# A change to a kernel

A Trainium2 kernel in raw Bass. Each change is traced through the code before it is run; then its result is given, and at the end why.

## The inputs

From the reference program:

~~~python
D_MODEL = 1024
BATCH = 1
SEQ = 1024
DEPTH = 1
D_MIX = D_MODEL
C_CONV = D_MIX // 4
C_POOL = D_MIX // 4
C_ATTN = D_MIX - C_CONV - C_POOL
DIFF_HEADS = 4
DIFF_HEAD_DIM = C_ATTN // (2 * DIFF_HEADS)
CONV_WIDTH = 31
POOL_WINDOWS = (2, 4, 8, 16)
POOL_GROUP = C_POOL // len(POOL_WINDOWS)
N_IN = 2 * C_CONV + C_POOL + 3 * C_ATTN
N_EXPERT_GROUPS = 4
EXPERTS_PER_GROUP = 4
N_EXPERTS = N_EXPERT_GROUPS * EXPERTS_PER_GROUP
D_EXPERT = D_MODEL // 4
MOE_TOP_K = 2
ATTN_BLOCK = 128
NORM_EPS = 1e-6
DEPTH_2 = 2
PLE_DIM = 256
EPS = 1e-6
MLA_HEADS = 4
MLA_Q_RANK = 384
MLA_KV_RANK = 256
MLA_NOPE = 128
MLA_ROPE = 64
MLA_V = 128
MLA_WIDTH = MLA_HEADS * MLA_V
ROPE_THETA = 10000.0
Q_BLOCK = 128
GLA_HEADS = 4
GLA_DK = 64
GLA_DV = 128
GLA_WIDTH = GLA_HEADS * GLA_DV
GLA_GATE_RANK = 16
GLA_TAU = 16.0
GLA_CHUNK = 64
D_MIX_2 = MLA_WIDTH + GLA_WIDTH
D_IN = sum(IN_SPLITS)
_drawn_inputs = setup_inputs
def setup_inputs(seed=0):
    out = dict(first_inputs(seed))
    for name, value in second_inputs(seed + 1).items():
        if name != "x":
            out[name + "_2"] = value
    return out
def setup_inputs(seed=0):
    import zlib
    import numpy as np
    out = dict(_drawn_inputs(seed))
    spreads = {}
    factors = {'conv_b': 3.333,
     'conv_ln_g': 4.686,
     'conv_ln_b': 5.549,
     'conv_pw_b': 3.004,
     'pool_scale': 4.021,
     'q_norm_g': 4.034,
     'k_norm_g': 3.552,
     'attn_sub_norm_g': 2.822,
     'router_g_b': 7.978,
     'router_e_b': 8.0,
     'ln_mix_2': 3.304,
     'mla_q_norm_2': 8.0,
     'mla_kv_norm_2': 8.0,
     'gla_b_gate_fwd_2': 4.463,
     'gla_b_gate_bwd_2': 4.271,
     'gla_out_norm_2': 6.697,
     'ple_norm_2': 8.0,
     'final_norm_2': 2.791}
    for name, (base, spread) in spreads.items():
        noise = np.random.default_rng([zlib.crc32(name.encode()), seed]).standard_normal(out[name].shape)
        drawn = base * np.exp(spread * noise) if base else spread * noise
        out[name] = __import__('jax').numpy.asarray(drawn.astype(out[name].dtype))
    for name, factor in factors.items():
        out[name] = (out[name] * factor).astype(out[name].dtype)
    return out
~~~

## The kernel

This version passes the check below. Parts that the changes do not touch are left out, as marked.

~~~python
from contextlib import ExitStack
import numpy as np
import concourse.bass as bass
from concourse import mybir
F32 = mybir.dt.float32
F32R = mybir.dt.float32r
I32 = mybir.dt.int32
U32 = mybir.dt.uint32
ALU = mybir.AluOpType
ACT = mybir.ActivationFunctionType
AX = mybir.AxisListType
ds = bass.ds
P = 128
S = 1024
D = 1024
NT = S // P
KD = D // P
HALF = 512
EPS = 1e-6
TAPS = 31
# ... lines 21 to 25 left out
PADP = 16
# ... lines 27 to 37 left out
V_AG, V_FG, V_CB, V_LG, V_LB, V_PB, V_PS, V_QG, V_KG, V_SG, V_FR, V_CW = 0, 8, 16, 18, 20, 22, 24, 26, 27, 28, 29, 37
NV1 = V_CW + 2 * TAPS
L_MIX, L_PLE, L_QN, L_KVN, L_GB, L_GO = 0, 8, 16, 19, 21, 25
# ... lines 41 to 60 left out
    def link(self, ins):
        self.n += 1
        ins.then_inc(self.semaphore, 1)
        self.eng.wait_ge(self.semaphore, self.base + self.n)
def settle(eng, semaphore):
    eng.sem_inc(semaphore, 1)
def accumulate(pe, o, pairs):
    last = len(pairs) - 1
    for i, (l, r) in enumerate(pairs):
        mm = pe.matmul(o, l, r, start=(i == 0), stop=(i == last))
    return mm
def accumulate_split(pe, o, parts, before=None):
    last = len(parts) - 1
    for i, (lh, ll, rh, rl) in enumerate(parts):
# ... lines 75 to 78 left out
        mm = pe.matmul(o, ll, rh, start=False, stop=(i == last))
    return mm
def program(nc, A, out):
    ctx = ExitStack()
    with ctx:
# ... lines 84 to 92 left out
        MIX = sb("MIX", [P, KD, S])
# ... lines 94 to 96 left out
        xn = sb("xn", [P, 2, D])
# ... lines 98 to 128 left out
        ident = sb("ident", [P, P])
        ones = sb("ones", [P, P])
        vec1 = sb("vec1", [P, NV1])
# ... lines 132 to 134 left out
        eps = sb("eps", [P, 1])
# ... lines 136 to 139 left out
        rope_w = sb("rope", [P, S + PADP])
# ... lines 141 to 147 left out
        pwb = small[:, 256:512].rearrange("p (c n) -> p c n", c=2)
        marks = sb("marks", [P, 48])
        ps = ctx.enter_context(nc.psum_tensor("ps", [P, 8, HALF], F32))
        psf = ps[:, :, :].rearrange("p b n -> p (b n)")
        def bank(b, n=HALF, at=0):
            return ps[:, b, at:at + n]
# ... lines 154 to 161 left out
        MXf = MIX[:, :, :].rearrange("p k t -> p (k t)")
# ... lines 163 to 165 left out
            return flat[:, i * S:(i + n) * S]
        u_pad = Hf[:, 0:2108].rearrange("p (c t) -> p c t", c=2)
        y_cv = Hf[:, 2108:4156].rearrange("p (c t) -> p c t", c=2)
        sq_cv = Hf[:, 0:2048].rearrange("p (c t) -> p c t", c=2)
        sig_g = Hf[:, 2108:4156].rearrange("p (c t) -> p c t", c=2)
        p_pad = Hf[:, 4156:6236].rearrange("p (c t) -> p c t", c=2)
# ... lines 172 to 178 stand in the diff
        qn = X[:, 9216:10240].rearrange("p (b n) -> p b n", b=2)
        V1 = WFf.rearrange("p (t n) -> p t n", t=NT)
        sS = [[slot(HTf, i) for i in range(3)], [slot(HTf, i) for i in (3, 4)]]
        ATb = slot(HTf, 5, 2).rearrange("p (b k q) -> p b k q", b=2, k=8)
# ... lines 183 to 188 stand in the diff
        TURNS = [sum(b // 4 + 1 for _, b in BLOCKS[:g]) for g in range(NB + 1)]
        qsum = stat[:, 0:16].rearrange("p (b g) -> p b g", b=2)
        qrs = stat[:, 16:32].rearrange("p (b g) -> p b g", b=2)
        lam4 = stat[:, 32:40]
        sm = sb("sm", [P, 4, 16])
        cpw = xn[:, 0, 512:1024].rearrange("p (k n) -> p k n", k=2)
# ... lines 195 to 233 left out
        wd = MXf[:, 0:4096].rearrange("p (b k n) -> p b k n", b=2, k=2)
# ... lines 235 to 237 left out
        in_row = slot(MXf, 6, 2).rearrange("p (c n) -> p c n", c=16)
# ... lines 239 to 241 left out
        hg = MXf[:, 4096:6144].rearrange("p (b n) -> p b n", b=2)
        hg_step = MXf[:, 4096:6144].rearrange("p (b n k) -> p b k n", b=2, k=KD)
# ... lines 244 to 253 left out
        hgT = MXf[:, 6144:8192].rearrange("p (b k n) -> p b k n", b=2, k=KD)
# ... lines 255 to 262 left out
        ks, Asum, Af, Ab = (MIX[:, i, :] for i in range(4))
# ... lines 264 to 273 left out
        sq_kv = [xn[:, 1, :], slot(X, 8)]
# ... lines 275 to 280 left out
        p_tok = [a.rearrange("p (t c) -> p t c", t=NT) for a in (slot(X, 3, 2), slot(MXf, 0, 2))]
        wpp = [a.rearrange("p (c n) -> p c n", c=2) for a in (slot(X, 5, 2), slot(MXf, 2, 2))]
# ... lines 283 to 290 left out
        kr0 = xn[64:P, 1, :]
# ... lines 292 to 319 left out
        b_w, b_ready, b_evac = sems("b_w", 3), sem("b_ready"), sems("b_evac", 2)
# ... lines 321 to 323 left out
        cv_dve, pool_d = sem("cv_dve"), sem("pool_d")
        pl_ready, pl_evac = sem("pl_ready"), sem("pl_evac")
        ln_pe, ln_dve, ln_act = sem("ln_pe"), sem("ln_dve"), sem("ln_act")
        pw_ready, pw_evac = sem("pw_ready"), sem("pw_evac")
        lam_e, padded = sem("lam_e"), sem("padded")
        pw_in = sem("pw_in")
        s_ready, s_max, s_neg, e_ready, a_ready, t_ready, at_evac, o_ready, o_cp, o_n, ot_ready, ot_evac = (
# ... lines 331 to 380 left out
        def nt_act(act, N, t, ready, stored=None, squares=None, scale=True):
            if t < NT:
# ... lines 383 to 387 left out
                act.activation(xn[:, t % 2, :] if squares is None else squares, H[:, t, :], ACT.Square, accum_out=ss[:, t:t + 1]).then_inc(n_ss, 1)
            if t >= 1 and scale:
# ... lines 390 to 393 left out
                act.activation(xn[:, (t - 1) % 2, :], H[:, t - 1, :], ACT.Copy, scale=rs[:, t - 1:t]).then_inc(n_xn, 1)
# ... lines 395 to 416 left out
        def part_hi(act, to, of):
            act.activation(to, of, ACT.Copy).then_inc(wh_ready, 1)
# ... lines 419 to 436 left out
        def ht_hi(act, t):
            act.wait_ge(n_ht, ht_ready(0, t + 1))
            ts = slice(t * P, (t + 1) * P)
            act.activation(HTr[:, :, ts], MIX[:, :, ts], ACT.Copy).then_inc(mx_hi, 1)
        def ht_lo(dve, t):
            dve.wait_ge(mx_hi, t + 1)
            ts = slice(t * P, (t + 1) * P)
            dve.tensor_tensor(MIXr[:, :, ts], MIX[:, :, ts], HTr[:, :, ts].bitcast(F32), ALU.subtract).then_inc(mx_lo, 1)
# ... lines 445 to 456 left out
        def mix1_hi(act, t):
            ts = slice(t * P, (t + 1) * P)
            act.activation(HTr[:, :, ts], MIX[:, :, ts], ACT.Copy).then_inc(mx_hi, 1)
        def mix1_lo(dve, t):
            dve.wait_ge(mx_hi, NT + t + 1)
            ts = slice(t * P, (t + 1) * P)
            dve.tensor_tensor(MIXr[:, :, ts], MIX[:, :, ts], HTr[:, :, ts].bitcast(F32), ALU.subtract).then_inc(mx_lo, 1)
# ... lines 464 to 480 left out
        def proj_piece(pe, r, i):
# ... lines 482 to 486 left out
            accumulate(pe, bank(proj_banks[r] + i % 2), [(pT[r][:, c, t * P:(t + 1) * P], wpp[r][:, c, n * HALF:(n + 1) * HALF]) for c in range(2)]).then_inc(pg_ready, 1)
        def proj_evac(act, r, i):
            t, n = i // 2, i % 2
            act.wait_ge(pg_ready, r * 2 * NT + i + 1)
            act.activation(proj[r][:, t, n * HALF:(n + 1) * HALF], bank(proj_banks[r] + i % 2), ACT.Copy).then_inc(pg_sg, 1)
# ... lines 492 to 521 left out
        def _(sp):
# ... lines 523 to 530 left out
            for u in range(6):
                c, kind = u // 3, u % 3
                if u == 3:
                    with nc.allow_non_contiguous_dma(reason="gains and biases, one value a partition"):
# ... lines 535 to 546 left out
                        sp.wait_ge(padded, 1)
                        for g in range(4):
                            r = slice(64 * (g % 2), 64 * (g % 2) + 64)
                            sp.dma_start(pwb[r, g // 2, r], A["pool_w"][0, g]).then_inc(pw_in, 16)
# ... lines 551 to 556 left out
            for b in range(3):
# ... lines 558 to 561 left out
                if b == 1:
                    sp.wait_ge(b_ready, 2)
                    sp.dma_start(cpw, A["conv_pw_w"][0].rearrange("(k p) n -> p k n", p=P)).then_inc(pw_in, 16)
# ... lines 565 to 567 left out
            sp.wait_ge(pw_ready, 4)
            sp.wait_ge(pl_ready, 4)
            for t in range(NT):
                sp.dma_start(H[:, t, :], A["x"][0, t * P:(t + 1) * P, :]).then_inc(x_in[t], 16)
            sp.wait_ge(o_ready, HEADS * NT)
# ... lines 573 to 587 left out
            with sp.Fori(0, NT // 2) as i:
                for p in range(2):
                    sp.wait_ge(n_xn, i * 2 + (NT + p + 1))
                    sp.dma_start(xn_dram[ds((i * 2 + p) * P, P), :], xn[:, p, :]).then_inc(xn_st[p], 16)
# ... lines 592 to 698 left out
        def _(pool):
# ... lines 700 to 703 left out
            pool.memset(ones[:, :], 1.0).then_inc(idready, 1)
            pool.memset(mhalf[:, :], -0.5)
            pool.memset(eps[:, :], EPS).then_inc(idready, 1)
            pool.memset(vec2[:, LAYERS, :], 0.0)
            pool.memset(pwb[:, :, :], 0.0).then_inc(padded, 1)
# ... lines 709 to 720 left out
            for c in range(2):
# ... lines 722 to 729 left out
                for lo, ww in ((0, wA), (64, wB)):
# ... lines 731 to 735 left out
                    last = pool.tensor_tensor(pp[r, 2 * PADP:W0], ww[r, 2 * PADP:W0], pp[r, 2 * PADP:W0], ALU.subtract)
                    chain.link(last)
            pool.sem_inc(pool_d, 1)
            for q in range(NB):
                o, ssq, rsq = on[:, q % 3, :], sm[:, q % 4, 8:9], sm[:, q % 4, 9:10]
                pool.wait_ge(o_cp, q + 1)
# ... lines 742 to 752 left out
            pool.wait_ge(o_ready, HEADS * NT)
# ... lines 754 to 804 left out
            def layer(L):
# ... lines 806 to 820 left out
                pool.memset(MIX[:, 2:4, :], 0.0).then_inc(z_ready, 1)
# ... lines 822 to 862 left out
        def _(act):
            with nc.allow_non_contiguous_dma(reason="a gain, one value a partition"):
                act.dma_start(vec1[:, V_AG:V_AG + 8], A["attn_norm_g"][0].rearrange("(c p) -> p c", p=P)).then_inc(ag_in, 16)
            for t in range(NT):
                nt_act(act, 0, t, lambda t: (x_in[t], 16), squares=psf[:, 6 * HALF:8 * HALF], scale=False)
# ... lines 868 to 882 left out
            act.wait_ge(padded, 3)
            for c in range(2):
                for half in range(2):
                    n = 6 * c + half
                    act.wait_ge(b_ready, n + 1)
                    act.activation(sig_g[:, c, half * HALF:(half + 1) * HALF], bank(n % 2), ACT.Sigmoid).then_inc(b_evac[n % 2], 1)
# ... lines 889 to 892 left out
                for half in range(2):
                    n = 6 * c + 4 + half
                    act.wait_ge(b_ready, n + 1)
                    act.activation(p_pad[:, c, PADP + half * HALF:PADP + (half + 1) * HALF], bank(n % 2), ACT.Copy).then_inc(b_evac[n % 2], 1)
# ... lines 897 to 900 left out
            act.activation(lam4[:, 2:4], lam4[:, 0:2], ACT.Exp).then_inc(lam_e, 1)
            for n in range(3 * NT):
                act.wait_ge(c_ready, n + 1)
                if n < 2 * NT:
# ... lines 905 to 907 left out
                    act.activation(qtok[:, n % 2, :], bank(n % 2), ACT.Copy)
                    act.activation(xn[:, n % 2, 0:HALF], bank(n % 2), ACT.Square).then_inc(c_evac, 1)
                else:
                    act.activation(V1[:, n - 2 * NT, :], bank(n % 2), ACT.Copy).then_inc(c_evac, 1)
                if n < NT:
                    c_hi(act, 1, n)
# ... lines 914 to 942 stand in the diff
                    b = BLOCKS[q][1]
                    for j in range(b // 4 + 1):
                        act.wait_ge(t_ready, TURNS[q] + j + 1)
                        if q >= 2:
                            act.wait_ge(o_ready, q - 1)
                        k = min(4, b + 1 - 4 * j)
                        act.activation(ATb[:, q % 2, 4 * j:4 * j + k, :], quads(4 + j)[:, 0:k, :], ACT.Copy).then_inc(at_evac, 1)
                if g < NB:
                    W = (BLOCKS[g][1] + 1) * P
                    for m in range(2):
                        act.wait_ge(s_neg, 2 * g + m + 1)
                        w = sS[m][g % (3 - m)][:, 0:W]
                        act.activation(w, w, ACT.Exp, bias=sm[:, g % 4, 2 + m:3 + m], accum_out=sm[:, g % 4, 4 + m:5 + m]).then_inc(e_ready, 1)
                if g >= 3:
                    q = g - 3
# ... lines 958 to 967 stand in the diff
            for t in range(3):
                mix1_hi(act, t)
            for t in range(NT):
                if t + 3 < NT:
                    mix1_hi(act, t + 3)
# ... lines 973 to 975 left out
            for half in range(2):
                act.wait_ge(rt_ready, half + 1)
                act.activation(lgT[:, half * HALF:(half + 1) * HALF], bank(half), ACT.Copy).then_inc(rt_cp, 1)
            proj_turn_evac(act, 1, 0)
            act.wait_ge(rx, 1)
            act.activation(ge, ge, ACT.Exp).then_inc(rx, 1)
            proj_turn_evac(act, 1, 1)
            act.wait_ge(rx, 3)
            act.activation(le, le, ACT.Exp).then_inc(rx, 1)
# ... lines 985 to 988 left out
            def gate_up_hi(i, o):
                p = o % 2
                act.wait_ge(m_wgu[p], i * 32 + (32 * (o // 2) + 32))
                for g in range(2):
                    act.activation(wgu_hi[:, g, :, :], wgu[:, p, g, K0:KD, :], ACT.Copy).then_inc(m_gh, 1)
            def rows_hi_of(i, o):
                act.wait_ge(m_ht, i * 2 + (o + 1))
                act.activation(hgT_hi[:, :, :], hgT[:, o % 2, K0:KD, :], ACT.Copy).then_inc(m_xh, 1)
            def down_hi(i, o):
                p = o % 2
                act.wait_ge(m_wd[p], i * 16 + (16 * (o // 2) + 16))
                for k in range(2):
                    act.activation(wd_hi[:, k, :], wd[:, p, k, :], ACT.Copy).then_inc(m_dh, 1)
            def expert_act(i, o):
                t = i * 2 + o
                if has(i, o - 1):
                    act.wait_ge(m_at, t)
                    wait_past(act, m_dn, i * 2 + (o - 1))
                    act.activation(act_hi[:, :, :], quads(4)[:, 0:2, :], ACT.Copy).then_inc(m_aT, 1)
# ... lines 1008 to 1014 left out
                if has(i, o - 1):
# ... lines 1016 to 1018 left out
                    act.activation(yb[:, p, :], psf[:, 6 * HALF:8 * HALF], ACT.Copy).then_inc(m_y, 1)
# ... lines 1020 to 1030 left out
            def rows_hi(act, L, t):
                act.wait_ge(n_ht, ht_ready(L * 2 + 2, t + 1))
                ts = slice(t * P, (t + 1) * P)
                act.activation(HTr[:, :, ts], MIX[:, :, ts], ACT.Copy).then_inc(mx_hi, 1)
# ... lines 1035 to 1038 left out
            def layer(L):
                hc = Chain(act, act_chain, L * PER)
                def unit_hi(u):
                    w, n = 1 - u % 2, UNITS[u][3]
                    act.wait_ge(u_w[u % 2], L * 16 * W_LAYER[u % 2] + 16 * W_SOFAR[u])
                    act.activation(wu_hi[:, w, :, 0:n], WF[:, w, :, 0:n], ACT.Copy).then_inc(uh_ready, 1)
# ... lines 1045 to 1051 left out
                def evac(kind, i, between=None):
                    u = UI[(kind, i)]
                    for half in range(2):
                        hs = slice(half * HALF, (half + 1) * HALF)
                        act.wait_ge(u_ready, L * 2 * NU + 2 * u + half + 1)
                        if kind == "kl":
                            for to, at, m in ((0, 0, 64), (64, 32, 32), (96, 0, 32)):
                                act.activation(krr[to:to + m, hs], ps[at:at + m, half, :], ACT.Copy)
                            act.wait_ge(lz_ready, L * 2 + 1)
                            act.activation(lr_rows[64:P, hs], ps[64:P, half, :], ACT.Copy).then_inc(lr_hi, 1)
                        if kind in ("gq", "gk"):
                            if i == 1:
                                act.wait_ge(*gla(L, "q", 1))
                            dup, scale = (q_dup, 64 ** -0.5) if kind == "gq" else (k_dup, 1.0)
                            for h in range(2):
                                for r in range(2):
                                    o = act.activation(dup[h][64 * r:64 * r + 64, hs], ps[64 * h:64 * h + 64, half, :], ACT.Copy, scale=scale)
                        if kind == "gv":
                            o = act.activation(gv[i % 2][:, hs], bank(half), ACT.Copy)
# ... lines 1071 to 1074 left out
                        if kind in ("cq", "ckv"):
# ... lines 1076 to 1079 left out
                            if (kind, i) == ("ckv", 1):
                                act.wait_ge(*gla(L, "done", 3))
                            to, sq = (c_q, sq_q) if kind == "cq" else (c_kv, sq_kv)
# ... lines 1083 to 1090 left out
                    if kind == "gv":
                        for half in range(2):
                            act.wait_ge(v_tp, L * 8 + (2 * i + half + 1))
                            act.activation(gv[i % 2][:, half * HALF:(half + 1) * HALF], bank(half), ACT.Copy).then_inc(v_ev, 1)
                def gate(h):
# ... lines 1096 to 1098 left out
                    for half in range(2):
                        hs, bias = slice(half * HALF, (half + 1) * HALF), vl[:, L_GB + h:L_GB + h + 1]
# ... lines 1101 to 1104 left out
                    act.activation(gt, gt, ACT.Ln, bias=ones[:, 0:1]).then_inc(g_act, 1)
                def exps(h):
# ... lines 1107 to 1110 left out
                    act.activation(gt, gt, ACT.Exp, scale=-1 / 16.0).then_inc(g_act, 1)
                    act.wait_ge(*gla(L, "d", h))
                    act.activation(la, la, ACT.Exp, scale=1 / 16.0).then_inc(g_act, 1)
# ... lines 1114 to 1116 left out
                    act.activation(decay, lasts, ACT.Exp, scale=1 / 16.0).then_inc(g_act, 1)
# ... lines 1118 to 1124 left out
                def square(h):
                    act.wait_ge(*gla(L, "o", h))
                    if h >= 1:
                        act.wait_ge(*gla(L, "done", h - 1))
# ... lines 1129 to 1131 left out
                def inv_rms(to, b, width, done):
# ... lines 1133 to 1135 left out
                    act.activation(to, to, ACT.Exp, scale=-0.5).then_inc(done, 1)
# ... lines 1137 to 1158 left out
                def latent_hi(i):
                    act.wait_ge(l_c, L * 2 + 1)
                    act.activation(cq_hi[:, i, :], c_q[i], ACT.Copy).then_inc(cqh_ready, 1)
                def up_hi(h):
                    act.wait_ge(uw[h % 2], L * 128 + 64 * (h // 2) + 64)
                    act.activation(uq_hi[h % 2][:, :, :], uq[h % 2], ACT.Copy).then_inc(uqh_ready, 1)
# ... lines 1165 to 1170 left out
                act.activation(kr_hi, kr, ACT.Copy).then_inc(z_ready, 1)
                assert hc.n == PER, hc.n
                def fill(f):
# ... lines 1174 to 1178 left out
                    act.activation(to, bank(f % 2), ACT.Copy).then_inc(fh_ready, 1)
                def weights_hi(i, k):
# ... lines 1181 to 1183 left out
                    act.activation(w_hi[n][:, k, :], WT[:, n, k, :], ACT.Copy).then_inc(wh_ready, 1)
                def mix_hi(t):
                    ts = slice(t * P, (t + 1) * P)
                    act.activation(HTr[:, :, ts], MIX[:, :, ts], ACT.Copy).then_inc(mx_hi, 1)
# ... lines 1188 to 1193 left out
                for g in range(STEPS):
                    if g < 4 * NT:
# ... lines 1196 to 1198 left out
                        act.activation(xn[:, g % 2, :], psf[:, (2 + 2 * (g % 2)) * HALF:(4 + 2 * (g % 2)) * HALF], ACT.Exp, scale=MLA_SCALE,
                                       bias=sm[:, g % 2, 1:2], accum_out=sm[:, g % 2, 2:3]).then_inc(a_e, 1)
# ... lines 1201 to 1205 left out
                    if 1 <= g <= 4 * NT:
# ... lines 1207 to 1210 left out
                        for i in range(2):
                            act.wait_ge(a_t[i], L * 4 * NT + q + 1)
                            act.activation(PTr[G % 2][:, 0, 4 * i:4 * i + 4, (q % 2) * P:(q % 2 + 1) * P], quads(6 + i), ACT.Copy).then_inc(pt_hi, 1)
# ... lines 1214 to 1256 left out
        def _(pe):
# ... lines 1258 to 1272 left out
            for u in range(6):
                pe.wait_ge(wl_ready, u + 1)
                for half in range(2):
                    n, hs = 2 * u + half, slice(half * HALF, (half + 1) * HALF)
                    if n >= 2:
                        pe.wait_ge(b_evac[n % 2], n // 2)
# ... lines 1279 to 1282 left out
            pe.wait_ge(b_evac[0], 6)
            pe.wait_ge(b_evac[1], 6)
            def turn(n):
# ... lines 1286 to 1288 left out
                for h in range(4):
                    tp = pe.transpose(bank(2 + n % 2, P, h * P), qn[:, n % 2, h * P:(h + 1) * P], ident[:, :])
                tp.then_inc(c_tp, 1)
            for n in range(3 * NT):
                blk, t = n // NT, n % NT
                ts = slice(t * P, (t + 1) * P)
                if t == 0 and blk < 2:
                    pe.wait_ge(wl_ready, 6 + (blk + 1) * KD)
                if n >= 2:
                    pe.wait_ge(c_evac, n - 1)
                accumulate_split(pe, bank(n % 2), [(HTr[:, k, ts], MIXr[:, k, ts], wc_hi[blk][:, k, :], WTr[:, blk % 2, k, :]) for k in range(KD)],
# ... lines 1300 to 1325 stand in the diff
                    W = (b + 1) * P
                    if g >= 1:
                        pe.wait_ge(s_max, 2 * g)
                    for j in range((W + HALF - 1) // HALF):
                        w = min(HALF, W - j * HALF)
                        for m in range(2):
                            r = slice(64 * m, 64 * m + 64)
                            mm = pe.matmul(bank(2 * m + j, w), qT[r, h, b * P:(b + 1) * P], kT[r, h, j * HALF:j * HALF + w], start=True, stop=True)
                    mm.then_inc(s_ready, 1)
                if 2 <= g < NB + 2:
                    q = g - 2
                    b = BLOCKS[q][1]
                    pe.wait_ge(a_ready, q + 1)
                    if q >= 1:
                        pe.wait_ge(at_evac, TURNS[q])
                    for j in range(b // 4 + 1):
                        for k in range(4 * j, min(4 * j + 4, b + 1)):
                            tp = pe.transpose(bank(4 + j, P, (k % 4) * P), sS[0][q % 3][:, k * P:(k + 1) * P], ident[:, :])
                        tp.then_inc(t_ready, 1)
                if 3 <= g < NB + 3:
                    q = g - 3
                    h, b = BLOCKS[q]
# ... lines 1348 to 1360 stand in the diff
                for t in range(NT):
                    u, ts = n * NT + t, slice(t * P, (t + 1) * P)
                    if u >= 2:
                        pe.wait_ge(wo_evac, u - 1)
                    if n == 0:
# ... lines 1366 to 1372 left out
            for half in range(2):
# ... lines 1374 to 1376 left out
                accumulate(pe, bank(half), [(WF[:, 0, k, :], HT[:, k, half * HALF:(half + 1) * HALF]) for k in range(KD)]).then_inc(rt_ready, 1)
            pe.wait_ge(rt_cp, 2)
            for t in range(NT):
                tp = pe.transpose(bank(2 + t // 4, P, (t % 4) * P), lgT[:, t * P:(t + 1) * P], ident[:, :])
# ... lines 1381 to 1388 left out
            pe.matmul(bank(7, 16), ones[:, :], upto[:, :, NT - 1:NT].rearrange("p e t -> p (e t)"), start=True, stop=True)
            pe.matmul(place, tri, MM.rearrange("p e t -> p t e"), start=True, stop=False)
            pe.matmul(place, ones[:, :], below.rearrange("p e t -> p t e"), start=False, stop=True).then_inc(rp_ready, 1)
# ... lines 1392 to 1401 left out
            def turn_rows(i, o):
# ... lines 1403 to 1405 left out
                for c in range(KD):
                    tp = pe.transpose(bank(c // 4, P, (c % 4) * P), hg_step[:, p, c, :], ident[:, :])
# ... lines 1408 to 1425 left out
            def turn_act(i, o):
                pe.wait_ge(m_act, i * 2 + (o + 1))
                pe.wait_ge(*m_at_tile(m_al, i, o - 1))
                for k in range(2):
                    tp = pe.transpose(bank(4, P, k * P), act_step[:, o % 2, k, :], ident[:, :])
# ... lines 1431 to 1455 left out
            def layer(L):
# ... lines 1457 to 1494 left out
                def inner(h):
# ... lines 1496 to 1505 left out
                    if h >= 1:
                        pe.wait_ge(*gla(L, "done", h - 1))
# ... lines 1508 to 1528 left out
                def squares(h):
                    pe.wait_ge(*gla(L, "sq", h))
# ... lines 1531 to 1557 left out
                pe.wait_ge(*gla(L, "done", 3))
# ... lines 1559 to 1602 left out
                for g in range(STEPS):
# ... lines 1604 to 1627 left out
                    if 1 <= g <= 4 * NT:
                        q = g - 1
                        pe.wait_ge(a_p, L * 4 * NT + q + 1)
                        for half in range(2):
                            if q >= 1:
                                pe.wait_ge(a_tev[half], L * 4 * NT + q)
                            for k in range(4):
                                tp = pe.transpose(bank(6 + half, P, k * P), xn[:, q % 2, (4 * half + k) * P:(4 * half + k + 1) * P], ident[:, :])
# ... lines 1636 to 1668 left out
        def _(dve):
# ... lines 1670 to 1672 left out
            for t in range(NT + 1):
                if t < NT:
                    dve.wait_ge(n_rs, t + 1)
                    dve.wait_ge(n_tp, t + 1)
                    dve.tensor_scalar(xn[:, t % 2, :], H[:, t, :], rs[:, t:t + 1], None, ALU.mult).then_inc(n_xn, 1)
                if t >= 1:
                    nt_dve(dve, 0, t - 1, vec1[:, V_AG:V_AG + 8], MIX)
# ... lines 1680 to 1688 left out
            dve.memset(p_pad[:, :, 0:PADP], 0.0).then_inc(padded, 1)
            dve.memset(u_pad[:, :, 0:PADC], 0.0).then_inc(padded, 1)
            dve.wait_ge(const_in, 16 * 19)
            chain.link(dve.tensor_scalar(vec1[:, V_QG:V_QG + 1], vec1[:, V_QG:V_QG + 1], DH ** -0.5, None, ALU.mult))
            chain.link(dve.tensor_scalar(vec1[:, V_SG:V_SG + 1], vec1[:, V_SG:V_SG + 1], 1.0 - LAM_INIT, None, ALU.mult))
            for i in range(2):
# ... lines 1695 to 1700 stand in the diff
                    dve.wait_ge(b_ready, n + 1)
                    dve.wait_ge(b_evac[n % 2], 3 * c + 1)
# ... lines 1703 to 1729 stand in the diff
                    if n >= 2:
                        dve.wait_ge(c_rs, n - 1)
                    dve.tensor_reduce(qsum[:, n % 2, :], xn[:, n % 2, 0:HALF].rearrange("p (g d) -> p g d", d=DH), AX.X, ALU.add).then_inc(c_red, 1)
                    if n < NT:
                        c_lo(dve, 1, n)
                    if n == 2 * NT - 1:
# ... lines 1736 to 1742 stand in the diff
                    if q >= 2:
                        dve.wait_ge(c_tp, q - 1)
                    dve.tensor_tensor(qn[:, q % 2, :].rearrange("p (g d) -> p g d", d=DH), qtok[:, q % 2, :].rearrange("p (g d) -> p g d", d=DH),
                                      qrs[:, q % 2, :].unsqueeze(2).to_broadcast([P, 8, DH]), ALU.mult).then_inc(c_qn, 1)
                if n >= 2:
                    q = n - 2
# ... lines 1749 to 1755 stand in the diff
                dve.wait_ge(ln_pe, half + 1)
                for c in range(2):
                    xc = dve.scalar_tensor_tensor(out=y_cv[:, c, hs], in0=bank(4 + half), scalar=-1.0 / 256, in1=y_cv[:, c, hs], op0=ALU.mult, op1=ALU.add)
# ... lines 1759 to 1766 stand in the diff
            dve.wait_ge(c_ready, 3 * NT)
            dve.wait_ge(idready, 4)
            for g in range(NB + 5):
                if g < NB and g % NT == 0:
                    h = BLOCKS[g][0]
# ... lines 1772 to 1774 left out
                if 1 <= g <= NB:
                    q = g - 1
                    W = (BLOCKS[q][1] + 1) * P
                    t = sm[:, q % 4, :]
                    dve.wait_ge(e_ready, 2 * q + 2)
                    chain.link(dve.reciprocal(t[:, 6:8], t[:, 4:6]))
# ... lines 1781 to 1783 left out
                if g < NB:
                    b = BLOCKS[g][1]
                    W = (b + 1) * P
                    for m in range(2):
# ... lines 1788 to 1792 left out
                        dve.tensor_tensor_reduce(sS[m][g % (3 - m)][:, 0:W], psf[:, 2 * m * HALF:2 * m * HALF + W], BH[:, S - P - b * P:S],
                                                 1.0, NEG, ALU.add, ALU.max, sm[:, g % 4, m:m + 1]).then_inc(s_max, 1)
                        dve.wait_ge(s_max, 2 * g + m + 1)
                        dve.tensor_scalar(sm[:, g % 4, 2 + m:3 + m], sm[:, g % 4, m:m + 1], -1.0, None, ALU.mult).then_inc(s_neg, 1)
                if g >= 5:
                    q = g - 5
                    h, b = BLOCKS[q]
                    dve.wait_ge(ot_ready, q + 1)
                    dve.tensor_scalar(MIX[:, 4 + h, b * P:(b + 1) * P], bank(7, P, (q % 4) * P), vec1[:, V_SG:V_SG + 1], None, ALU.mult).then_inc(ot_evac, 1)
# ... lines 1802 to 1805 left out
            for u in range(2 * NT):
# ... lines 1807 to 1815 left out
                if u >= NT + 2:
                    nt_dve(dve, 1, t - 2, vec1[:, V_FG:V_FG + 8])
            for t in (NT - 2, NT - 1):
                nt_dve(dve, 1, t, vec1[:, V_FG:V_FG + 8])
# ... lines 1820 to 1839 left out
            chain.link(dve.reciprocal(g_p, g_sum))
# ... lines 1841 to 1854 left out
            chain.link(dve.reciprocal(den, den))
# ... lines 1856 to 1974 left out
            def layer(L):
# ... lines 1976 to 1979 left out
                def rows_lo(t):
# ... lines 1981 to 1984 left out
                    dve.tensor_tensor(Hr[:, t, :, :], MIX[:, :, ts], HTr[:, :, ts].bitcast(F32), ALU.subtract).then_inc(mx_lo, 1)
# ... lines 1986 to 2048 left out
                def finish(h):
# ... lines 2050 to 2056 left out
                    dve.scalar_tensor_tensor(out=MIX[:, 4 + h, :], in0=sqg, scalar=vl[:, L_GO:L_GO + 1], in1=MIX[:, 4 + h, :], op0=ALU.mult, op1=ALU.mult).then_inc(g_dve, 1)
# ... lines 2058 to 2108 left out
                def mix_lo(j, t):
                    dve.wait_ge(mx_hi, mx_at(L, 1 + j, t))
                    ts = slice(t * P, (t + 1) * P)
                    dve.tensor_tensor(MIXr[:, :, ts], MIX[:, :, ts], HTr[:, :, ts].bitcast(F32), ALU.subtract).then_inc(mx_lo, 1)
# ... lines 2113 to 2117 left out
                for g in range(STEPS):
                    if 1 <= g <= 4 * NT:
# ... lines 2120 to 2122 left out
                        dve.tensor_scalar(xn[:, q % 2, :], xn[:, q % 2, :], sm[:, q % 2, 3:4], None, ALU.mult).then_inc(a_p, 1)
                    if g < 4 * NT:
                        dve.wait_ge(a_s, L * 4 * NT + g + 1)
                        hc.link(dve.tensor_reduce(sm[:, g % 2, 0:1], psf[:, (2 + 2 * (g % 2)) * HALF:(4 + 2 * (g % 2)) * HALF], AX.X, ALU.max))
                        dve.tensor_scalar(sm[:, g % 2, 1:2], sm[:, g % 2, 0:1], -MLA_SCALE, None, ALU.mult).then_inc(a_neg, 1)
# ... lines 2128 to 2206 left out
~~~

## The check

Each version is built for the chip and then run in the instruction-level simulator with its race detector on. The run must end, and the outputs must be finite and agree with the reference within bounds. A version can fail by a data race, a semaphore race, a deadlock, NaN or inf, wrong values, a read of memory that it has not written, or a refusal by the build. The simulator fills memory that was never written with NaN and refuses most reads of bytes that still belong to an earlier tile.

## Change 1, to the kernel above

~~~diff
--- before.py
+++ after.py
@@ -172,7 +172,7 @@
         wA = Hf[:, 6236:7276]
         fix16 = Hf[:, 7276:7292]
         wB = rope_w[:, 0:S + PADP]
-        r_cv = MXf[:, 0:1024]
+        r_cv = xn[:, 1, :]
         qT = X[:, 0:4096].rearrange("p (h t) -> p h t", h=4)
         kT = X[:, 4096:8192].rearrange("p (h t) -> p h t", h=4)
         qtok = X[:, 8192:9216].rearrange("p (b n) -> p b n", b=2)
@@ -183,6 +183,8 @@
         BH = slot(HTf, 7)
         on = xn[:, 0, 0:384].rearrange("p (b q) -> p b q", b=3)
         osq = xn[:, 0, 384:512]
+        LN_SUMS, LN_SQUARES, POOLED, POINTWISE = 2 * NT + 4, 2 * NT + 6, 2, 6
+        EARLY = (6, 12, 18, 20)
         ORDER = [b for i in range(NT // 2) for b in (NT - 1 - i, i)]
         BLOCKS = [(h, b) for h in range(HEADS) for b in ORDER]
         NB = len(BLOCKS)
@@ -914,29 +916,32 @@
                 if n == 2 * NT - 1:
                     for k in range(KD):
                         c_hi(act, 2, k)
-            for c in range(2):
-                for half in range(2):
-                    n = 2 * c + half
-                    act.wait_ge(pl_ready, n + 1)
-                    act.activation(MIX[:, 2 + c, half * HALF:(half + 1) * HALF], bank(n), ACT.Copy, scale=vec1[:, V_PS + c:V_PS + c + 1]).then_inc(pl_evac, 1)
-            for half in range(2):
-                act.wait_ge(ln_dve, half + 1)
-                for c in range(2):
-                    sq = act.activation(sq_cv[:, c, half * HALF:(half + 1) * HALF], y_cv[:, c, half * HALF:(half + 1) * HALF], ACT.Square)
-                sq.then_inc(ln_act, 1)
-            for half in range(2):
-                act.wait_ge(ln_pe, half + 3)
-                act.activation(r_cv[:, half * HALF:(half + 1) * HALF], bank(6 + half), ACT.Sqrt, scale=1.0 / 256, bias=eps[:, 0:1]).then_inc(ln_act, 1)
+                if n == LN_SUMS + 1:
+                    for half in range(2):
+                        act.wait_ge(ln_dve, half + 1)
+                        for c in range(2):
+                            sq = act.activation(sq_cv[:, c, half * HALF:(half + 1) * HALF], y_cv[:, c, half * HALF:(half + 1) * HALF], ACT.Square)
+                        sq.then_inc(ln_act, 1)
+                if n == LN_SQUARES + 1:
+                    for half in range(2):
+                        act.wait_ge(ln_pe, half + 3)
+                        act.activation(r_cv[:, half * HALF:(half + 1) * HALF], bank(6 + half), ACT.Ln, scale=1.0 / 256, bias=eps[:, 0:1]).then_inc(ln_act, 1)
+                    act.wait_ge(ln_act, 4)
+                    act.activation(r_cv, r_cv, ACT.Exp, scale=-0.5).then_inc(ln_act, 1)
             for half in range(2):
                 act.wait_ge(ln_dve, half + 3)
                 for c in range(2):
                     yy = y_cv[:, c, half * HALF:(half + 1) * HALF]
                     si = act.activation(yy, yy, ACT.Silu, scale=vec1[:, V_LG + c:V_LG + c + 1], bias=vec1[:, V_LB + c:V_LB + c + 1])
                 si.then_inc(ln_act, 1)
-            for n in range(4):
-                half, m = n // 2, n % 2
-                act.wait_ge(pw_ready, n + 1)
-                act.activation(MIX[:, m, half * HALF:(half + 1) * HALF], bank(n), ACT.Identity, bias=vec1[:, V_PB + m:V_PB + m + 1]).then_inc(pw_evac, 1)
+            def pooled(i):
+                c, half = i // 2, i % 2
+                act.wait_ge(pl_ready, i + 1)
+                act.activation(MIX[:, 2 + c, half * HALF:(half + 1) * HALF], bank(7), ACT.Copy, scale=vec1[:, V_PS + c:V_PS + c + 1]).then_inc(pl_evac, 1)
+            def pointwise(i):
+                half, m = i // 2, i % 2
+                act.wait_ge(pw_ready, i + 1)
+                act.activation(MIX[:, m, half * HALF:(half + 1) * HALF], bank(7), ACT.Identity, bias=vec1[:, V_PB + m:V_PB + m + 1]).then_inc(pw_evac, 1)
             for g in range(NB + 3):
                 if 2 <= g < NB + 2:
                     q = g - 2
@@ -958,10 +963,14 @@
                     act.wait_ge(o_ready, q + 1)
                     if q >= 3:
                         act.wait_ge(ot_ready, q - 2)
-                    act.activation(on[:, q % 3, :], bank(6, P, (q % 4) * P), ACT.Copy, scale=sm[:, q % 4, 6:7])
+                    act.activation(on[:, q % 3, :], bank(6, P, (q % 2) * P), ACT.Copy, scale=sm[:, q % 4, 6:7])
                     if q >= 1:
                         act.wait_ge(o_cp, q)
-                    act.activation(osq, bank(6, P, (q % 4) * P), ACT.Square, scale=sm[:, q % 4, 6:7], accum_out=sm[:, q % 4, 8:9]).then_inc(o_cp, 1)
+                    act.activation(osq, bank(6, P, (q % 2) * P), ACT.Square, scale=sm[:, q % 4, 6:7], accum_out=sm[:, q % 4, 8:9]).then_inc(o_cp, 1)
+                if 0 <= g - POOLED < 4:
+                    pooled(g - POOLED)
+                if 0 <= g - POINTWISE < 4:
+                    pointwise(g - POINTWISE)
                 if NB - NT <= g < NB:
                     o_hi(act, 0, g - (NB - NT))
             act.wait_ge(ot_evac, NB)
@@ -1300,26 +1309,33 @@
                                  (lambda k: pe.wait_ge(wl_ready, 6 + 2 * KD + k + 1)) if n == 2 * NT else None).then_inc(c_ready, 1)
                 if 2 <= n < 2 * NT + 2:
                     turn(n - 2)
+                if n == LN_SUMS:
+                    pe.wait_ge(cv_dve, 1)
+                    for half in range(2):
+                        accumulate(pe, bank(4 + half), [(ones[:, :], y_cv[:, c, half * HALF:(half + 1) * HALF]) for c in range(2)]).then_inc(ln_pe, 1)
+                if n == LN_SQUARES:
+                    for half in range(2):
+                        pe.wait_ge(ln_act, half + 1)
+                        accumulate(pe, bank(6 + half), [(ones[:, :], sq_cv[:, c, half * HALF:(half + 1) * HALF]) for c in range(2)]).then_inc(ln_pe, 1)
             pe.wait_ge(c_evac, 3 * NT)
             pe.wait_ge(c_tev, 2 * NT)
-            pe.wait_ge(pool_d, 1)
-            pe.wait_ge(pw_in, 80)
-            for c in range(2):
-                for half in range(2):
-                    pe.matmul(bank(2 * c + half), pwb[:, c, :], p_pad[:, c, PADP + half * HALF:PADP + (half + 1) * HALF], start=True, stop=True).then_inc(pl_ready, 1)
-            pe.wait_ge(cv_dve, 1)
-            for half in range(2):
-                accumulate(pe, bank(4 + half), [(ones[:, :], y_cv[:, c, half * HALF:(half + 1) * HALF]) for c in range(2)]).then_inc(ln_pe, 1)
-            for half in range(2):
-                pe.wait_ge(ln_act, half + 1)
-                accumulate(pe, bank(6 + half), [(ones[:, :], sq_cv[:, c, half * HALF:(half + 1) * HALF]) for c in range(2)]).then_inc(ln_pe, 1)
-            pe.wait_ge(pl_evac, 4)
-            pe.wait_ge(pw_in, 80)
-            for n in range(4):
-                half, m = n // 2, n % 2
-                pe.wait_ge(ln_act, half + 5)
-                accumulate(pe, bank(n), [(cpw[:, c, m * P:(m + 1) * P], y_cv[:, c, half * HALF:(half + 1) * HALF]) for c in range(2)]).then_inc(pw_ready, 1)
-            pe.wait_ge(pw_evac, 4)
+            pe.wait_ge(ln_act, 4)
+            def pooled(i):
+                c, half = i // 2, i % 2
+                if i == 0:
+                    pe.wait_ge(pool_d, 1)
+                    pe.wait_ge(pw_in, 80)
+                else:
+                    pe.wait_ge(pl_evac, i)
+                pe.matmul(bank(7), pwb[:, c, :], p_pad[:, c, PADP + half * HALF:PADP + (half + 1) * HALF], start=True, stop=True).then_inc(pl_ready, 1)
+            def pointwise(i):
+                half, m = i // 2, i % 2
+                if i == 0:
+                    pe.wait_ge(pl_evac, 4)
+                else:
+                    pe.wait_ge(pw_evac, i)
+                pe.wait_ge(ln_act, half + 6)
+                accumulate(pe, bank(7), [(cpw[:, c, m * P:(m + 1) * P], y_cv[:, c, half * HALF:(half + 1) * HALF]) for c in range(2)]).then_inc(pw_ready, 1)
             for g in range(NB + 5):
                 if g < NB:
                     h, b = BLOCKS[g]
@@ -1348,13 +1364,17 @@
                     pe.wait_ge(at_evac, TURNS[q + 1])
                     if q >= 1:
                         pe.wait_ge(o_cp, q)
-                    accumulate(pe, bank(6, P, (q % 4) * P), [(ATb[:, q % 2, k, :], V1[:, k, h * P:(h + 1) * P]) for k in range(b + 1)]).then_inc(o_ready, 1)
+                    accumulate(pe, bank(6, P, (q % 2) * P), [(ATb[:, q % 2, k, :], V1[:, k, h * P:(h + 1) * P]) for k in range(b + 1)]).then_inc(o_ready, 1)
                 if g >= 5:
                     q = g - 5
                     pe.wait_ge(o_n, q + 1)
                     if q >= 1:
                         pe.wait_ge(ot_evac, q)
-                    pe.transpose(bank(7, P, (q % 4) * P), on[:, q % 3, :], ident[:, :]).then_inc(ot_ready, 1)
+                    pe.transpose(bank(6, P, (2 + q % 2) * P), on[:, q % 3, :], ident[:, :]).then_inc(ot_ready, 1)
+                if 0 <= g - POOLED < 4:
+                    pooled(g - POOLED)
+                if 0 <= g - POINTWISE < 4:
+                    pointwise(g - POINTWISE)
             pe.wait_ge(ot_evac, NB)
             for n in range(2):
                 pe.wait_ge(wl_ready, W_O + (n + 1) * KD)
@@ -1695,6 +1715,22 @@
                 chain.link(dve.tensor_tensor(lamt[:, 2 * i, :], lamt[:, 2 * i, :], lamt[:, 2 * i + 1, :], ALU.mult))
                 chain.link(dve.tensor_reduce(lam4[:, i:i + 1], lamt[:, 2 * i, :], AX.X, ALU.add))
             dve.sem_inc(lam_e, 1)
+            PASSES = [(c, j) for c in range(2) for j in range(TAPS)]
+            done = 0
+            def convolve(last):
+                nonlocal done
+                while done < min(last, len(PASSES)):
+                    c, j = PASSES[done]
+                    w = vec1[:, V_CW + TAPS * c + j:V_CW + TAPS * c + j + 1]
+                    uu = u_pad[:, c, j:j + S]
+                    if j == 0:
+                        for half in range(2):
+                            dve.wait_ge(b_evac[half], 3 * c + 2)
+                        o = dve.tensor_scalar(y_cv[:, c, :], uu, w, vec1[:, V_CB + c:V_CB + c + 1], ALU.mult, ALU.add)
+                    else:
+                        o = dve.scalar_tensor_tensor(out=y_cv[:, c, :], in0=uu, scalar=w, in1=y_cv[:, c, :], op0=ALU.mult, op1=ALU.add)
+                    chain.link(o)
+                    done += 1
             for c in range(2):
                 for half in range(2):
                     n = 6 * c + 2 + half
@@ -1703,27 +1739,16 @@
                     dve.tensor_tensor(u_pad[:, c, PADC + half * HALF:PADC + (half + 1) * HALF], bank(n % 2),
                                       sig_g[:, c, half * HALF:(half + 1) * HALF], ALU.mult).then_inc(b_evac[n % 2], 1)
                 if c == 0:
+                    dve.wait_ge(padded, 3)
                     for u in range(3, 6):
                         b_lo(dve, u)
+                        convolve(EARLY[u - 3])
+            convolve(EARLY[3])
             for k in range(KD):
                 c_lo(dve, 0, k)
             dve.wait_ge(lam_e, 2)
             chain.link(dve.tensor_tensor(lam4[:, 4:5], lam4[:, 2:3], lam4[:, 3:4], ALU.subtract))
             chain.link(dve.tensor_scalar(lam4[:, 4:5], lam4[:, 4:5], LAM_INIT, -1.0, ALU.add, ALU.mult))
-            dve.wait_ge(padded, 3)
-            tap = 0
-            def convolve(last):
-                nonlocal tap
-                while tap < min(last, TAPS):
-                    for c in range(2):
-                        w = vec1[:, V_CW + TAPS * c + tap:V_CW + TAPS * c + tap + 1]
-                        uu = u_pad[:, c, tap:tap + S]
-                        if tap == 0:
-                            o = dve.tensor_scalar(y_cv[:, c, :], uu, w, vec1[:, V_CB + c:V_CB + c + 1], ALU.mult, ALU.add)
-                        else:
-                            o = dve.scalar_tensor_tensor(out=y_cv[:, c, :], in0=uu, scalar=w, in1=y_cv[:, c, :], op0=ALU.mult, op1=ALU.add)
-                    chain.link(o)
-                    tap += 1
             for n in range(2 * NT + 2):
                 if n < 2 * NT:
                     dve.wait_ge(c_evac, n + 1)
@@ -1736,7 +1761,7 @@
                         for k in range(KD):
                             c_lo(dve, 2, k)
                     else:
-                        convolve(5 * (n + 1) // 4)
+                        convolve(EARLY[3] + 2 * (n + 1))
                 if 1 <= n <= 2 * NT:
                     q = n - 1
                     dve.wait_ge(c_rs, q + 1)
@@ -1749,7 +1774,7 @@
                     dve.wait_ge(c_tp, q + 1)
                     to, gc = (qT, V_QG) if q < NT else (kT, V_KG)
                     dve.tensor_scalar(to[:, :, (q % NT) * P:(q % NT + 1) * P], quads(2 + q % 2), vec1[:, gc:gc + 1], None, ALU.mult).then_inc(c_tev, 1)
-            convolve(TAPS)
+            convolve(len(PASSES))
             dve.drain().then_inc(cv_dve, 1)
             for half in range(2):
                 hs = slice(half * HALF, (half + 1) * HALF)
@@ -1759,8 +1784,7 @@
                 xc.then_inc(ln_dve, 1)
             for half in range(2):
                 hs = slice(half * HALF, (half + 1) * HALF)
-                dve.wait_ge(ln_act, half + 3)
-                chain.link(dve.reciprocal(r_cv[:, hs], r_cv[:, hs]))
+                dve.wait_ge(ln_act, 5)
                 for c in range(2):
                     yn = dve.tensor_tensor(y_cv[:, c, hs], y_cv[:, c, hs], r_cv[:, hs], ALU.mult)
                 yn.then_inc(ln_dve, 1)
~~~

### Trace

1. Hunks in order, without judgement.
 - `r_cv` moves from `MXf[:, 0:1024]` to `xn[:, 1, :]`.
 - New constants: LN_SUMS=20, LN_SQUARES=22, POOLED=2, POINTWISE=6, `EARLY = (6, 12, 18, 20)`.
 - ACT: squares run at n=21. Ln and Exp run at n=23 in place of Sqrt. `pooled` and `pointwise` become functions that read bank 7.
 - ACT blocks: o is read from bank 6, column (q%2)*P, and the two functions are called at g=2..5 and 6..9.
 - PE: sums into banks 4 and 5 at n=20, squares into 6 and 7 at n=22, then `pe.wait_ge(ln_act, 4)`. The final waits on pl_evac and pw_evac move into the functions.
 - PE blocks: o goes to bank 6 at (q%2)*P. The transpose of `on` moves from bank 7 to bank 6 at (2+q%2)*P.
 - DVE: `convolve` walks (c, tap) passes, starts early, and waits on `padded` and `b_evac`. The reciprocal is gone, and both multiplies wait for ln_act 5.
 - The DVE line that reads bank 7 for `ot_evac` is not in the diff, so it needs a look.

2. That last line first. DVE context prints `dve.tensor_scalar(MIX[:, 4 + h, ...], bank(7, P, (q % 4) * P), ...).then_inc(ot_evac, 1)`. PE now writes `pe.transpose(bank(6, P, (2 + q % 2) * P), on[:, q % 3, :], ident[:, :])`. Does any hunk alter the reader? The DVE hunks end at the `yn` multiply (before.py lines 1759 to 1766, after.py up to about 1790). The reader stands at about line 1800 of before.py, outside every hunk and printed in full. So DVE still reads bank 7, where no transpose lands any more.

3. What does bank 7 hold at each read? The reader runs at DVE g=5 for q=0, columns 0:128, after `ot_ready` 1.
 - Bank 7 has been written by the squares sums at n=22 (all 512 columns), by pooled(0..3) at PE g=2..5 and by pointwise(0..3) at g=6..9. Each of these is 512 wide.
 - For q=0, bank 7 holds pooled(2) or pooled(3) values. A middle trip, q=10 at g=15, reads pointwise(3), columns 256:384. The last trip, q=NB-1, reads the same stale block.
 - All of these bytes are written and finite, so neither NaN nor an unwritten read arises. MIX[:, 4+h] would receive pool or pointwise results scaled by V_SG instead of attention.

4. Is there also a race on bank 7? PE at g=5 issues the transpose of q=0 (`ot_ready` 1) and then `pooled(3)`, a matmul into bank 7 whose only wait is `pl_evac` 3. DVE at g=5 needs `ot_ready` 1 and then reads bank 7, columns 0:128.
 - Nothing puts the DVE read before PE's `pooled(3)` write. Nothing puts it after either, because the newest PE increments that DVE has waited for by then, `s_ready` 6 and `ot_ready` 1, both come ahead of `pooled(3)` on PE.
 - The same bytes are written by PE and read by DVE without order. At g=6, transpose q=1 waits for `ot_evac` 1 and is followed by `pointwise(0)`, while DVE reads columns 128:256 for q=1 after `ot_ready` 2. That is unordered again, and the same holds for pointwise(1..3) at g=7..9.
 - ACT's `pooled(3)` read of bank 7 is likewise unordered with DVE's read. This is a true overlap in address, not only in bank.

5. Bank 6 is a second place. PE at g=5 runs `accumulate(pe, bank(6, P, 0), ...)` for q=2, `o_ready` 3, and then transposes q=0 into bank 6 columns 256:384. Its waits are `o_n` 1 and, for later q, `ot_evac` q.
 - ACT at g=5 waits `o_ready` 3 and reads bank 6 columns 0:128 twice, incrementing `o_cp` to 3. PE waits for `o_cp` 3 only at g=6. The transpose may therefore write bank 6 while ACT reads it.
 - The columns differ, but the Trainium skill's PSUM page says that two engines on one bank and quadrant at once collide whatever the columns. This is a bank conflict that nothing orders.
 - The old code kept the transpose in bank 7, apart from o.

6. The early part: can anything fail before these? `y_cv` and `sig_g` share Hf 2108:4156.
 - Pass 0 writes y_cv[:, 0] after DVE's gating of c=0, with `b_evac[half]` at least 2. PE's n=4 and n=5 wait for count 2, so the third increment cannot stand in.
 - ACT's sigmoid of c=1 touches only half 1. Pass 31 comes at n=5 (20+12=32) behind `b_evac` 5. `padded` 3 and `const_in` are waited for before the first tap.

7. The pipeline at n=20..23:
 - PE waits `cv_dve`, which needs turns up to n=17 only, and ln_pe reaches 2.
 - DVE centres, ln_dve reaches 2, and ACT squares at n=21 (ln_act 2). PE at n=22 sums (ln_pe 4).
 - ACT at n=23 runs Ln (ln_act 3, 4), waits for 4, and Exp makes 5. DVE multiplies to ln_dve 4, and Silu gives 6 and 7.
 - `pointwise` waits for half+6, which agrees. No cycle appears.

8. `r_cv` in xn[:, 1, :]: its last earlier printed reader is DVE's reduce of n=15, before the drain behind `cv_dve`. `cpw`, `on` and `osq` all lie in xn[:, 0]. MIX is written by `pooled` only after PE has finished its MIXr reads, through `pl_ready`. exp(-0.5 ln v) equals the old 1/sqrt(v), and eps keeps v positive.

9. SP waits for `pw_ready` 4, now at g=9, before loading H. PE's last reads of y_cv and p_pad are covered by `pw_ready` 4 and `pl_ready` 4. Only the x loads stand between that wait and `o_ready`, so the blocks are not starved.

10. `pw_evac` 4 is no longer waited for. ACT is strict FIFO, and later `o_cp` increments lead to `ot_evac` NB, which closes the MIX reads.

11. Weighing. The stale bank 7 read would give wrong values at the end of the run. Before any comparison, the detector meets unordered accesses: ACT's read against PE's transpose in bank 6 at g=5, and DVE's read against `pooled(3)` in bank 7. The forecast is a data race, with wrong values behind it.

Verdict before the run: it fails with a data race (chance of passing: 4 in 100).

### Result

The version failed with a data race.

~~~text
PsumBankConflict: PSUM bank conflict (core 0): DVE READ(ps) and the earlier Activation READ(ps) both use PSUM bank 7, partitions 0-31, and nothing orders them: the earlier instruction is Activation instruction #149 and engine DVE is only synchronized with Activation instructions through #148.
Prior Instruction I-2382 : ACT Activation wait:S[pl_ready]>=3 out=[dt.float32@MIX_set+3072:[[8192, 128], [1, 512]]] in=[dt.float32@ps_set+3584:[[4096, 128], [1, 512]], 0, dt.float32@vec1_set+25:[[99, 128], [1, 1]], 0] func=ActivationFunctionType.Copy  update:S[pl_evac]++1
Current Instruction I-12485 : DVE TensorScalarPtr wait:S[ot_ready]>=1 out=[dt.float32@MIX_set+4992:[[8192, 128], [1, 128]]] in=[dt.float32@ps_set+3584:[[4096, 128], [1, 128]], dt.float32@vec1_set+28:[[99, 128], [1, 1]]] op0=AluOpType.mult reverse0=False op1=AluOpType.bypass reverse1=False apply_transpose=False is_tensor_scalar_addr=False is_scalar_tensor_tensor=False is_tensor_tensor_scan=False negate_second_output=False  update:S[ot_evac]++1
~~~

## Trying a fix

Steps 2, 4 and 5 found it. The message's earlier Activation read, `pl_ready` 3, is `pooled(2)`; the DVE read, `ot_ready` 1, is q=0. The repair returns the transpose to bank 7 and alternates it there with `pooled` and `pointwise`, avoiding bank 6 handshakes in every block.

~~~diff
--- before.py
+++ after.py
@@ -1371,5 +1371,11 @@
                     if q >= 1:
                         pe.wait_ge(ot_evac, q)
-                    pe.transpose(bank(6, P, (2 + q % 2) * P), on[:, q % 3, :], ident[:, :]).then_inc(ot_ready, 1)
+                    if g <= POINTWISE:
+                        pe.wait_ge(pl_evac, g - POOLED)
+                    elif g <= POINTWISE + 4:
+                        pe.wait_ge(pw_evac, g - POINTWISE)
+                    pe.transpose(bank(7, P, (q % 4) * P), on[:, q % 3, :], ident[:, :]).then_inc(ot_ready, 1)
+                    if g < POINTWISE + 4:
+                        pe.wait_ge(ot_evac, q + 1)
                 if 0 <= g - POOLED < 4:
                     pooled(g - POOLED)
~~~

At g=5 to 10 the transpose waits for the previous evacuation, `pl_evac` 3 and 4, then `pw_evac` 1 to 4. At g=5 to 9 it is evacuated before the next matmul enters bank 7. The new risk is a cycle, but DVE at g needs only PE's scores and transpose of g and ACT's exponentials of g-1. Bank 6 keeps only o. A fault in a left-out line could still show, so the forecast is a pass with some doubt. Chance of passing: 84 in 100.

The patched version passed the check.

The patch cures the fault: the writer is back on the reader's bank, and every user of bank 7 is ordered. The run, not made on a chip, tests the waits together, not each alone. The patch gives up the transpose's place in bank 6 and the overlap of DVE's evacuation with the side matmuls at g=5 to 9. "Steps 2, 4 and 5": step 5 is a separate bank 6 conflict. "needs only" rests on left-out DVE lines.

## Why change 1 failed

The deciding rule is that two engines on one PSUM bank and quadrant must be ordered. It comes from the message and from the Trainium skill's PSUM page, which counts reads against reads. Before the change, PE waited for `pw_evac` 4 ahead of the loop and kept the transposes in bank 7. A chip would be harmed too: collisions are possible, and DVE would take pool or pointwise results for attention.

The trace in hindsight. Step 2 decided it: the reader was left on bank 7 while its writer moved. Step 4 showed that nothing orders that reader with the side work. Its reasons hold, though the pair differs: the trace named `pooled(3)` on PE and ACT, while the message names ACT's `pooled(2)`. The missing orders differ: `pooled(2)` has to end before DVE's read, which the patch gets from `pl_evac` 3 ahead of the transpose, and `pooled(3)` has to start after it, which the patch gets from `ot_evac` 1. Step 11 ranked "PE's transpose in bank 6 at g=5" among the accesses met first; the message names bank 7.

Step 1 is inexact where it says that the final waits "move into the functions": the `pointwise` function waits for `pw_evac` 3 at most, and the wait for 4 is dropped, as step 10 says. Step 6 is inexact where it says that the sigmoid of c=1 "touches only half 1": it writes both halves of `sig_g[:, 1]` and leaves `sig_g[:, 0]` alone. Step 5's bank 6 conflict follows from the printed waits but was not reported; the patched version does not have it, since its transposes are in bank 7.

The passing run keeps the early convolution, `r_cv` in `xn` and `pw_ready` 4 at g=9, which bears out in the simulator what steps 6 to 9 conclude. It does not test step 10, because PE now waits for `pw_evac` 4 at g=10.

To carry over. When a change moves a PSUM result to another bank, find its reader on the other engine and check that it moved too. When a bank gains a second user, check that any two accesses by different engines to one quadrant of it are ordered by semaphores, in either direction, two reads included.
